# A change to a kernel

A Trainium2 kernel in raw Bass. Each change is traced through the code before it is run; then its result is given, and at the end why.

## The inputs

From the reference program:

~~~python
D_MODEL = 1024
BATCH = 1
SEQ = 256
DEPTH = 2
N_MIXERS = 2
N_HEADS = 16
HEAD_DIM = D_MODEL // N_HEADS
BLOCK_Q = 128
POOL_WINDOWS = (2, 4, 8, 16)
N_POOL_GROUPS = len(POOL_WINDOWS)
POOL_GROUP = D_MODEL // N_POOL_GROUPS
D_FF = 2816
PLE_DIM = 256
EPS = 1e-6
CHUNK = 64
Q_BLOCK = 128
ROPE_THETA = 10000.0
LN_EPS = 1e-5
RMS_EPS = 1e-6
DN_ALPHA = (2 * DEPTH) ** 0.25
DN_BETA = (8 * DEPTH) ** -0.25
N_MLA = (DEPTH + 1) // 2
N_DSA = DEPTH // 2
MLA_HEADS = 8
MLA_NOPE = 128
MLA_ROPE = 64
MLA_V = 128
MLA_Q_RANK = 384
MLA_KV_RANK = 256
MLA_IN = MLA_Q_RANK + MLA_KV_RANK + MLA_ROPE
DSA_HEADS = 8
DSA_HEAD_DIM = D_MODEL // DSA_HEADS
IDX_HEADS = 8
IDX_DIM = 64
DSA_TOPK_MAX = 256
DSA_HD = DSA_HEADS * DSA_HEAD_DIM
DSA_IN = 3 * DSA_HD + IDX_HEADS * IDX_DIM + IDX_DIM + IDX_HEADS
PEER_HEADS = 8
PEER_NKEYS = 128
PEER_EXPERTS = PEER_NKEYS * PEER_NKEYS
PEER_QDIM = 256
PEER_TOPK = 16
PEER_TOK_BLOCK = 128
_drawn_inputs = setup_inputs
def setup_inputs(seed=0):
    out = dict(first_inputs(seed))
    for name, value in second_inputs(seed + 1).items():
        if name != "x":
            out[name + "_2"] = value
    return out
def setup_inputs(seed=0):
    import zlib
    import numpy as np
    out = dict(_drawn_inputs(seed))
    spreads = {}
    factors = {'q_norm': 3.008,
     'k_norm': 3.19,
     'norm_ple': 3.528,
     'mla_q_norm_2': 8.0,
     'mla_kv_norm_2': 8.0}
    for name, (base, spread) in spreads.items():
        noise = np.random.default_rng([zlib.crc32(name.encode()), seed]).standard_normal(out[name].shape)
        drawn = base * np.exp(spread * noise) if base else spread * noise
        out[name] = __import__('jax').numpy.asarray(drawn.astype(out[name].dtype))
    for name, factor in factors.items():
        out[name] = (out[name] * factor).astype(out[name].dtype)
    return out
~~~

## The kernel

This version passes the check below. Parts that the changes do not touch are left out, as marked.

~~~python
import numpy as np
from contextlib import ExitStack, contextmanager
import concourse.bass as bass
from concourse import mybir
F32 = mybir.dt.float32
F32R = mybir.dt.float32r
U32 = mybir.dt.uint32
ALU = mybir.AluOpType
ACT = mybir.ActivationFunctionType
AX_X = mybir.AxisListType.X
P = 128
# ... lines 12 to 17 stand in the diff
FC = D_FF // P
HEADS, HD = 16, 64
WINDOWS = (2, 4, 8, 16)
EPS, LN_EPS = 1e-6, 1e-5
ALPHA = (2 * DEPTH) ** 0.25
# ... lines 23 to 26 left out
NK = 128
K16 = 16
UNIT = 1024
RAW, SPLIT = 6, 4
# ... lines 31 to 37 left out
IDENT, IOTA, HALF, ONE, QG, KG, G_MLA = 0, 128, 256, 257, 258, 259, 260
G_NORM = 265
G_LN = G_NORM + 8 * KD
N_CONST = G_LN + 2 * DEPTH * 2 * KD
ARENA = NK * T
A_Q, A_K, A_V, A_QT, A_KT = 0, 2048, 4096, 6144, 8192
# ... lines 44 to 47 left out
A_XN, A_SQ = 28672, 30720
A_POOLC, A_SCALE = 10240, 12288
# ... lines 50 to 77 left out
    at = 0
    for part, count in unit_plan():
# ... lines 80 to 85 left out
DOWN_1, UP_1 = unit_at("down", 1), unit_at("up", 1)
# ... lines 87 to 93 stand in the diff
ROW_RING, DIAG_RING, GROUP = 9, 8, 2
# ... lines 95 to 113 left out
class Tally:
    def __init__(self, eng, start=()):
        self.eng, self.at, self.step, self.i = eng, dict(start), {}, None
# ... lines 117 to 119 left out
    def after(self, sem, n=1):
        self.at[sem.name] = self.at.get(sem.name, 0) + n
        return self.value(sem)
    skip = after
# ... lines 124 to 126 left out
        self.step = {s.name: n for s, n in steps}
# ... lines 128 to 134 left out
        self.i, self.step = None, {}
def program(nc, stream, x_in_dram, consts, stickc, poolc, scalec, ropec, lnc, subkeys, out):
    with ExitStack() as ctx:
# ... lines 138 to 140 left out
        arena = ctx.enter_context(nc.sbuf_tensor("arena", [P, ARENA], F32))
# ... lines 142 to 153 left out
        def sem(name):
            return ctx.enter_context(nc.semaphore(name))
        x = sb("x", [P, TB, D])
        w_hi = sb("w_hi", [P, SPLIT, UNIT], F32R)
        cst = sb("cst", [P, N_CONST])
        zero = sb("zero", [1, P], F32R)
        small = sb("small", [P, 96])
# ... lines 161 to 165 left out
        ps = ctx.enter_context(nc.psum_tensor("ps", [P, 8, 512], F32))
        landed = [sem(f"landed{s}") for s in range(RAW)]
# ... lines 168 to 180 stand in the diff
        turned = sem("turned")
# ... lines 182 to 225 left out
        relay_out = [sem(f"relay_out{s}") for s in range(RELAY_OUT)]
        relay_turned = sem("relay_turned")
# ... lines 228 to 237 left out
        ident = cst[:, IDENT:IDENT + P]
        iota = cst[:, IOTA:IOTA + P]
        def area(at, n):
            return arena[:, at:at + n]
        def tok(at, n):
            return area(at, TB * n).rearrange("p (b n) -> p b n", b=TB)
        def blk(at, n, w=T):
# ... lines 245 to 251 stand in the diff
        silu, prod = blk(A_FFN, 2), blk(A_FFN + 2 * T, 2)
        keep = arena[:, :].rearrange("p (c t) -> p c t", t=T)
        stay, logw = blk(A_STAY, HEADS, PAIR), blk(A_LOGW, HEADS, PAIR)
        sigma = tok(A_Q, D)
        ln_g, ln_b = pad[:, 0:D], pad[:, D:2 * D]
        N_PAIRS = HEADS // 2
        near = pad[:, 0:HOT * 4 * NK].rearrange("p (s n) -> p s n", n=NK)
        gate_cells = nc.dram_tensor("gate_cells", [NK * NK * T, 1], F32)
        token = sb("token", [P, TB])
        cell, experts = hot[:, 0, :].bitcast(U32), hot[:, 1, :]
        both_rows = nc.dram_tensor("both_rows", [NK * NK, 2 * D], F32)
# ... lines 263 to 268 stand in the diff
            u = Q_EARLY + n
            return [] if n % 2 or u >= 2 * H2 else [v for v in (u, u + 1) if v < 2 * H2]
# ... lines 271 to 290 stand in the diff
                pool.tensor_tensor(small[:, dst:dst + n], small[:, src:src + n],
                                   cst[:, HALF:HALF + 1].broadcast_to([P, n]), ALU.pow).then_inc(rstd_ready, 1)
# ... lines 293 to 300 stand in the diff
                    s = (first + n) % RELAY_IN
                    if n >= RELAY_IN:
                        pool.wait_ge(relay_turned, first + n - RELAY_IN + 1)
                    pool.dma_start(area(A_RELAY_IN + UNIT * s, UNIT),
                                   stream[DOWN_1 + first + n]).then_inc(relay_in[s], 16)
                for n in range(RELAY_IN):
                    load(n)
                for n in range(PER_FFN):
                    s = (first + n) % RELAY_OUT
                    pool.wait_ge(relay_turned, first + n + 1)
                    for a in range(4):
                        rows = both_rows[P * (first + n):P * (first + n) + P, T * a:T * a + T]
                        pool.dma_start(rows.rearrange("(c r) k -> r c k", r=32),
                                       arena[32 * a:32 * a + 32, A_RELAY_OUT + UNIT * s:A_RELAY_OUT + UNIT * s + UNIT]
# ... lines 315 to 322 stand in the diff
                for n in range(half * part, half * part + half):
# ... lines 324 to 334 left out
            def load_gates(copies):
                rows = gate_cells.rearrange("(c i t) o -> c i (t o)", c=NK, i=NK)
                for b in range(TB):
                    pool.wait_ge(scattered[b], 16 * PICKS // TB)
                for c in range(NK):
                    if c >= GATE_RING:
                        pool.wait_ge(weighted, c - GATE_RING + 1)
                    pool.dma_start(hot[:, c % GATE_RING, :], rows[c]).then_inc(gates_in[c % GATE_RING], 16)
                    copy_up(copies[len(copies) * c // NK:len(copies) * (c + 1) // NK])
            def copy_up(units):
                for n in units:
                    if n >= 2:
                        pool.wait_ge(up_copied[n % 2], 16 * (n // 2))
                    pool.dma_start(both_rows[P * n:P * n + P, D:2 * D], stream[UP_1 + n]).then_inc(up_copied[n % 2], 16)
# ... lines 349 to 371 left out
            for i in range(DEPTH):
                norm()
                relay(2 * i)
                x_changed()
                norm()
                if i == 0:
                    pool.dma_start(area(A_STICKC, STICK_COLS), stickc).then_inc(stick_in, 16)
                else:
                    pool.dma_start(area(A_POOLC, 2048), poolc).then_inc(pool_in, 16)
                    pool.dma_start(area(A_SCALE, D), scalec).then_inc(pool_in, 16)
                if i == 0:
                    power(32, 64, 32)
                    power(32, 64, 32)
                    pool.wait_ge(stick_in, t.after(stick_in, 16))
                    stick_breaking()
                x_changed()
                norm()
                relay(2 * i + 1)
                x_changed()
                norm()
                if i == 0:
                    pool.wait_ge(blank_ready, 1)
                blank(i)
                x_changed()
            for i in range(DEPTH):
                at = M_ROPE if i == 0 else S_ROPE
                pool.dma_start(area(at, ROPE_COLS), ropec).then_inc(rope_in, 16)
                pool.dma_start(pad[:, :], lnc[2 * i]).then_inc(ln_in, 16)
# ... lines 400 to 402 left out
                else:
# ... lines 404 to 421 stand in the diff
            units = [0]
            def step(ins):
                ins.then_inc(act_step, 1)
                act.wait_ge(act_step, t.after(act_step))
            def split(n=1):
                for _ in range(n):
                    u = units[0]
                    units[0] += 1
                    act.wait_ge(landed[u % RAW], t.after(landed[u % RAW], 16))
                    free = t.after(unit_used)
                    if u >= SPLIT:
                        act.wait_ge(unit_used, free)
# ... lines 434 to 449 stand in the diff
                    if gain is None:
                        ins = act.activation(act_hi[:, 2 * b:2 * b + 2, :], ps[:, 4 + b, :], ACT.Copy)
                    else:
                        for k in (2 * b, 2 * b + 1):
                            ins = act.activation(act_hi[:, k, :], ps[:, 4 + b, (k % 2) * T:(k % 2) * T + T],
                                                 ACT.Copy, scale=cst[:, gain + k:gain + k + 1])
                    ins.then_inc(turned_hi, 1)
            def turned_ln(n):
                for b in range(4):
                    act.wait_ge(turned, t.after(turned))
# ... lines 460 to 466 left out
            def keep_turned(dst, banks, gain=1.0):
                for n, b in enumerate(banks):
                    act.wait_ge(turned, t.after(turned))
                    act.activation(dst[:, 512 * n:512 * n + 512], ps[:, b, :], ACT.Copy,
                                   scale=gain).then_inc(turned_kept, 1)
            def product_done():
                act.wait_ge(unit_used, t.value(unit_used))
            def keep_acc(dst, s, n=D, func=ACT.Copy):
                product_done()
# ... lines 476 to 497 stand in the diff
                    group = range(first, first + STICK_GROUP)
# ... lines 499 to 504 left out
                    for p in group:
                        m = ln[:, 2 * (p % 4):2 * (p % 4) + 2, :]
                        act.activation(m, m, ACT.Ln, bias=cst[:, ONE:ONE + 1]).then_inc(ln_done, 1)
# ... lines 508 to 517 left out
            def attention(sm_at, pt_at):
                sm, pT = blk(sm_at, H2, PAIR), blk(pt_at, H2, PAIR)
                for n in range(H2 + 2):
                    if n < H2:
                        act.wait_ge(max_ready, t.after(max_ready))
                        for b, (lo, hi) in enumerate(((0, P), (P, PAIR))):
                            ins = act.activation(sm[:, n, lo:hi], sm[:, n, lo:hi], ACT.Exp,
                                                 bias=stats[:, 2 * n + b:2 * n + b + 1],
                                                 accum_out=stats[:, 16 + 2 * n + b:17 + 2 * n + b])
# ... lines 527 to 532 left out
            def layer_norm():
                for b in range(TB):
                    act.wait_ge(mean_ready, t.after(mean_ready))
                    act.activation(sq[:, b, :], x[:, b, :], ACT.Square,
                                   bias=small[:, 12 + b:13 + b],
                                   accum_out=small[:, 10 + b:11 + b]).then_inc(stat_ready, 1)
            def exp_gates(n, at):
                act.wait_ge(best_ready, t.after(best_ready))
                e = gates[:, at:at + K16]
                act.activation(e, e, ACT.Exp, bias=stats[:, n:n + 1],
                               accum_out=stats[:, 16 + n:17 + n]).then_inc(gates_exp, 1)
# ... lines 544 to 549 left out
            def gathered():
# ... lines 551 to 569 left out
                for n in range(ITEMS):
# ... lines 571 to 584 left out
                    if n + 2 < ITEMS:
# ... lines 586 to 602 stand in the diff
                    split(KD)
                    keep_acc(v_tok, 0)
# ... lines 605 to 626 stand in the diff
                    c_tok = tok(M_C, 704)
                    split(KD)
                    product_done()
                    for b in range(TB):
                        ins = act.activation(c_tok[:, b, :], acc(0, 704)[:, b, :], ACT.Copy)
                    ins.then_inc(acc_kept, 1)
                    act.wait_ge(acc_kept, KEPT_MLA)
                    for c, (lo, hi) in enumerate(((0, Q_RANK), (Q_RANK, Q_RANK + KV_RANK))):
                        for b in range(TB):
                            ins = act.activation(sq[:, b, lo:hi], c_tok[:, b, lo:hi], ACT.Square,
                                                 accum_out=small[:, 8 + 2 * c + b:9 + 2 * c + b])
                    ins.then_inc(stat_ready, 1)
                    for b in range(3):
                        act.wait_ge(turned, t.after(turned))
# ... lines 641 to 730 left out
        def _(dve):
            t = Tally(dve)
            units = [0]
            relayed = [0]
            def step(ins):
                ins.then_inc(dve_step, 1)
                dve.wait_ge(dve_step, t.after(dve_step))
            def split(n=1):
                for _ in range(n):
                    u = units[0]
                    units[0] += 1
                    dve.wait_ge(hi_done, t.after(hi_done))
                    dve.tensor_tensor(w_lo[:, u % RAW, :], raw[:, u % RAW, :],
# ... lines 744 to 753 stand in the diff
                    if gain is None:
# ... lines 755 to 762 left out
            def low_with_gain(k, src, gain):
                return dve.scalar_tensor_tensor(act_lo[:, k, :], src, cst[:, gain + k:gain + k + 1],
                                                act_hi[:, k, :].bitcast(F32), ALU.mult, ALU.subtract)
            def turned_ln():
                for b in range(4):
# ... lines 768 to 785 stand in the diff
                    if n >= RELAY_OUT:
                        dve.wait_ge(relay_out[n % RELAY_OUT], 64 * (n // RELAY_OUT))
                    dve.transpose(area(A_RELAY_OUT + UNIT * (n % RELAY_OUT), UNIT)
                                  .rearrange("p (c k s) -> p c k s", c=4, k=KD),
                                  area(A_RELAY_IN + UNIT * (n % RELAY_IN), UNIT)
                                  .rearrange("p (k c r) -> p c k r", k=KD, c=4)).then_inc(relay_turned, 1)
                def relays(c):
# ... lines 793 to 816 stand in the diff
                flat = rows.rearrange("p b n -> p (b n)")
                sqf = sq.rearrange("p b n -> p (b n)")
                step(dve.tensor_tensor(sqf, flat, flat, ALU.mult))
                split()
                step(dve.tensor_reduce(small[:, 32:64], sqf.rearrange("p (h d) -> p h d", d=HD), AX_X, ALU.add))
                dve.tensor_scalar(small[:, 32:64], small[:, 32:64], scale, eps, ALU.mult,
                                  ALU.add).then_inc(var_ready, 1)
                split(4)
                dve.wait_ge(rstd_ready, t.after(rstd_ready))
                heads = flat.rearrange("p (h d) -> p h d", d=HD)
                dve.tensor_tensor(heads, heads, small[:, 64:96].unsqueeze(2).broadcast_to([P, 32, HD]),
                                  ALU.mult).then_inc(rows_ready, 1)
# ... lines 829 to 833 left out
            def stick_breaking():
# ... lines 835 to 840 left out
                for p in range(N_PAIRS):
# ... lines 842 to 846 left out
                    dve.scalar_tensor_tensor(soft[:, s, :], z, 0.0, ln[:, r, :], ALU.max,
                                             ALU.add).then_inc(soft_done, 1)
# ... lines 849 to 896 left out
            def layer_norm(rows=False):
# ... lines 898 to 901 left out
                for b in range(TB):
                    step(dve.scalar_tensor_tensor(x[:, b, :], x[:, b, :], ALPHA, acc(0)[:, b, :], ALU.mult,
                                                  ALU.add, accum_out=small[:, 8 + b:9 + b]))
                    dve.tensor_scalar(small[:, 12 + b:13 + b], small[:, 8 + b:9 + b], -1.0 / D, None,
# ... lines 906 to 915 stand in the diff
                dve.wait_ge(ln_in, t.after(ln_in, 16))
                for b in range(TB):
                    xb = x[:, b, :]
                    step(dve.tensor_tensor(xb, xb, ln_g, ALU.mult))
# ... lines 920 to 930 stand in the diff
                    head_norm(k_tok, 1.0 / HD, EPS)
# ... lines 932 to 964 stand in the diff
                    split(KD)
                    dve.wait_ge(acc_kept, t.after(acc_kept))
                    dve.wait_ge(rope_in, t.after(rope_in, 16))
# ... lines 968 to 973 left out
                    dve.wait_ge(stat_ready, t.after(stat_ready))
                    dve.tensor_scalar(small[:, 0:2], small[:, 8:10], 1.0 / Q_RANK, EPS, ALU.mult, ALU.add)
                    dve.tensor_scalar(small[:, 2:4], small[:, 10:12], 1.0 / KV_RANK, EPS, ALU.mult,
                                      ALU.add).then_inc(var_ready, 1)
                    dve.wait_ge(rstd_ready, t.after(rstd_ready))
# ... lines 979 to 982 left out
                    ins.then_inc(rows_ready, 1)
# ... lines 984 to 990 left out
                    rope(heads_of(M_ROT, H2, ROPE), heads_of(M_QR, H2, ROPE), heads_of(M_RA, H2, ROPE),
                         heads_of(M_RB, H2, ROPE), tables, 32).then_inc(rows_ready, 1)
# ... lines 993 to 997 left out
                else:
# ... lines 999 to 1037 left out
                    rope(heads_of(S_KROT, H2, P), heads_of(A_K, H2, P), heads_of(S_RA, H2, P),
                         heads_of(S_RB, H2, P), wide, 64).then_inc(rows_ready, 1)
# ... lines 1040 to 1047 left out
                    t.skip(acc_kept)
                    step(dve.tensor_scalar(sel, work, TAKEN / 2, NEG, ALU.is_gt, ALU.mult))
                    attention(S_SM, sel, P ** -0.5)
# ... lines 1051 to 1056 stand in the diff
                eq = pad[:, X_P0:X_P0 + 2 * T].rearrange("p (k a) -> p k a", a=K16)
# ... lines 1058 to 1108 left out
                def decode(n):
                    step(dve.tensor_tensor(eq, i16.unsqueeze(1).broadcast_to([P, 2 * K16, K16]),
                                           ab_f.unsqueeze(2).broadcast_to([P, 2 * K16, K16]), ALU.is_equal))
                    for f in range(2):
                        half = eq[:, K16 * f:K16 * f + K16, :]
# ... lines 1114 to 1130 left out
                def merge(n, half):
                    mine, h, b = picks_of(n), n // TB, n % TB
                    first = slice(column(b), column(b) + K16 * h)
# ... lines 1134 to 1150 left out
                    if half and h:
                        dve.tensor_tensor(weights[:, mine], gates[:, mine], sums, ALU.add).then_inc(value_ready, 1)
# ... lines 1153 to 1160 left out
                def rows_gathered():
                    def weigh(g):
                        dve.wait_ge(gelu_done, g + 1)
# ... lines 1164 to 1170 stand in the diff
                    step(ins)
                    def dot(p, b):
                        dve.wait_ge(row_in[p % ROW_RING], 16 * (p // ROW_RING + 1))
                        dve.scalar_tensor_tensor(
                            row[:, p % ROW_RING, 0:D], row[:, p % ROW_RING, 0:D], 1.0, x_rows[:, b, :], ALU.mult, ALU.mult,
                            accum_out=dots[:, p:p + 1]).then_inc(dot_done, 1)
# ... lines 1177 to 1200 left out
                step(dve.scalar_tensor_tensor(p1[:, 0:P], ident, 1.0, iota, ALU.mult, ALU.mult,
                                              accum_out=token[:, 0:1]))
# ... lines 1203 to 1221 left out
                for c in range(NK - RING):
                    split()
                    if c + RING + 2 < NK:
                        weigh_chunk(c + RING + 2)
# ... lines 1226 to 1231 stand in the diff
            t = Tally(pe)
# ... lines 1233 to 1237 left out
            def mm3(dst, lhs, rhs, first, last, **kw):
                pe.matmul(dst, lhs[0], rhs[0], start=first, stop=False, **kw)
                pe.matmul(dst, lhs[0], rhs[1], start=False, stop=False, **kw)
                return pe.matmul(dst, lhs[1], rhs[0], start=False, stop=last, **kw)
            def w(s, lo, n):
# ... lines 1243 to 1249 stand in the diff
                    s = unit()
                    for b in range(TB):
                        lhs = a(at + k, P * b, P)
                        for lo in range(0, n, 512):
# ... lines 1254 to 1259 stand in the diff
            def turn(blocks, bank):
                for n, src in enumerate(blocks):
                    for b in range(TB):
                        ins = pe.transpose(ps[:, bank, T * n + P * b:T * n + P * b + P], src[:, b, :], ident)
                ins.then_inc(turned, 1)
# ... lines 1265 to 1284 stand in the diff
                              start=True, stop=False, skip_group_check=True)
            def ffn():
                def features(dst, fresh=False):
# ... lines 1288 to 1293 left out
                def gate_up(s, fresh=False):
                    features(ps[:, 4 + s, 0:T], fresh).then_inc(unit_used, 1)
                    features(ps[:, 4 + s, T:2 * T]).then_inc(unit_used, 1)
                def down(s, last=False):
                    pe.wait_ge(h_lo_ready, t.after(h_lo_ready))
# ... lines 1299 to 1307 stand in the diff
                with t.loop(5, [(lo_done, 12), (h_lo_ready, 4)]):
# ... lines 1309 to 1314 left out
            def stick_breaking():
# ... lines 1316 to 1318 left out
                pe.wait_ge(stick_in, 16)
# ... lines 1320 to 1390 left out
            pe.wait_ge(consts_in, 16)
            for i in range(DEPTH):
# ... lines 1393 to 1395 left out
                if i == 0:
# ... lines 1397 to 1401 left out
                    pe.wait_ge(rows_ready, t.after(rows_ready))
                    turn_rows(q_tok, range(4, 8))
                    pe.wait_ge(acc_kept, t.after(acc_kept))
# ... lines 1405 to 1411 stand in the diff
                    pe.wait_ge(pool_in, t.after(pool_in, 32))
                    mats = area(A_POOLC, 2048).rearrange("p (g b t) -> p g b t", g=4, b=TB)
                    for bank in range(4):
                        for n in range(2):
                            c = slice(P * (2 * bank + n), P * (2 * bank + n) + P)
                            dst = ps[:, 4 + bank, T * n:T * n + T]
# ... lines 1418 to 1420 left out
                        ins.then_inc(turned, 1)
                    pe.wait_ge(act_ready, t.after(act_ready, 4))
                    s0, s1 = unit(), unit()
                    for b in range(TB):
                        for g in range(4):
# ... lines 1426 to 1431 stand in the diff
                norm()
                rows(0, KD)
                sp_, s0, s1 = unit(), unit(), unit()
# ... lines 1435 to 1448 stand in the diff
                if i == 0:
                    c_tok, krd = tok(M_C, 704), tok(M_KRD, P)
                    rows(0, KD, 704)
                    pe.wait_ge(rows_ready, t.after(rows_ready))
# ... lines 1453 to 1610 left out
def _columns(w, chunk=P):
# ... lines 1612 to 1627 left out
        order = [("g", 0), ("u", 0)]
# ... lines 1629 to 1689 left out
def _shape_tables():
# ... lines 1691 to 1704 left out
    for at, dim in ((0, ROPE), (512, P)):
        inv = np.float32(10000.0) ** (-np.arange(0, dim, 2, dtype=np.float32) / np.float32(dim))
        ang = np.arange(T, dtype=np.float32)[:, None] * inv[None, :].astype(np.float32)
        half = dim // 2
# ... lines 1709 to 1711 left out
    chunk = np.arange(T) // 64
# ... lines 1713 to 1741 left out
~~~

## The check

Each version is built for the chip and then run in the instruction-level simulator with its race detector on. The run must end, and the outputs must be finite and agree with the reference within bounds. A version can fail by a data race, a semaphore race, a deadlock, NaN or inf, wrong values, a read of memory that it has not written, or a refusal by the build. The simulator fills memory that was never written with NaN and refuses most reads of bytes that still belong to an earlier tile.

## Change 1, to the kernel above

~~~diff
--- before.py
+++ after.py
@@ -12,6 +12,8 @@
 D = 1024
 T = 256
 TB = T // P
+HALVES = 2
+PARTS = TB * HALVES
 KD = D // P
 DEPTH = 2
 D_FF = 2816
@@ -87,7 +89,7 @@
 N_MAIN = DOWN_1
 RELAY_IN, RELAY_OUT = 6, 6
 A_RELAY_IN, A_RELAY_OUT = 0, 6144
-RELAY_PLAN = [2] + [2, 1] * 9 + [1, 2] + [0]
+RELAY_PLAN = [2] + [2, 1] * 10 + [0]
 PER_FFN = sum(RELAY_PLAN)
 ITEMS = TB * H2
 PICKS = ITEMS * K16
@@ -168,13 +170,15 @@
         hi_done = sem("hi_done")
         lo_done = sem("lo_done")
         unit_used = sem("unit_used")
-        x_in, consts_in, stick_in, pool_in, rope_in, ln_in, subkeys_in = (
-            sem(n) for n in ("x_in", "consts_in", "stick_in", "pool_in", "rope_in", "ln_in", "subkeys_in"))
+        x_in = [sem(f"x_in{b}") for b in range(TB)]
+        consts_in, stick_in, pool_in, rope_in, ln_in, subkeys_in = (
+            sem(n) for n in ("consts_in", "stick_in", "pool_in", "rope_in", "ln_in", "subkeys_in"))
         act_step = sem("act_step")
         dve_step = sem("dve_step")
         x_ready = sem("x_ready")
         stat_ready = sem("stat_ready")
         mean_ready = sem("mean_ready")
+        part_done = sem("part_done")
         var_ready = sem("var_ready")
         rstd_ready = sem("rstd_ready")
         rows_ready = sem("rows_ready")
@@ -245,7 +249,7 @@
             return area(at, n * w).rearrange("p (k t) -> p k t", k=n)
         def acc(s, n=D):
             return ps[:, 4 * s:4 * s + 4, :].rearrange("p (b h) c -> p b (h c)", b=TB)[:, :, 0:n]
-        diag, sq = tok(A_XN, P), tok(A_SQ, D)
+        sq = tok(A_SQ, D)
         xT = blk(A_XN, KD)
         q_tok, k_tok, v_tok = tok(A_Q, D), tok(A_K, D), tok(A_V, D)
         qT, kT = blk(A_QT, KD), blk(A_KT, KD)
@@ -263,6 +267,8 @@
         index = area(E_INDEX, PICKS).bitcast(U32)
         dots, gelus, gates, weights = (hot[:, n, :] for n in range(4))
         diags, row = blk(E_DIAG, DIAG_RING, NK), blk(E_ROWS, ROW_RING, 2 * D)
+        def half(h):
+            return slice(D // HALVES * h, D // HALVES * h + D // HALVES)
         def column(n):
             return PICKS // TB * (n % TB) + K16 * (n // TB)
         def item_units(n):
@@ -271,20 +277,21 @@
         block = ctx.enter_context(nc.Block())
         @block.sync
         def _(sp):
-            sp.dma_start(x[:, :, :], x_in_dram.rearrange("(b p) d -> p b d", b=TB)).then_inc(x_in, 16)
+            for b in range(TB):
+                sp.dma_start(x[:, b, :], x_in_dram[P * b:P * b + P, :]).then_inc(x_in[b], 16)
+            sp.dma_start(cst[:, :], consts).then_inc(consts_in, 16)
             for u in range(RAW):
                 sp.dma_start(raw[:, u, :], stream[u]).then_inc(landed[u], 16)
             with sp.Fori(1, -(-N_MAIN // RAW)) as i:
                 for s in range(RAW):
                     sp.wait_ge(unit_used, i * RAW + (s - RAW + 1))
                     sp.dma_start(raw[:, s, :], stream[i * RAW + s]).then_inc(landed[s], 16)
-            sp.wait_ge(x_ready, TB * (4 * DEPTH + 2 * DEPTH))
+            sp.wait_ge(x_ready, PARTS * 4 * DEPTH + TB * 2 * DEPTH)
             sp.dma_start(out.rearrange("(b p) d -> p b d", b=TB), x[:, :, :]).then_inc(out_done, 16)
             sp.wait_ge(out_done, 16)
         @block.gpsimd
         def _(pool):
             t = Tally(pool)
-            pool.dma_start(cst[:, :], consts).then_inc(consts_in, 16)
             pool.wait_ge(consts_in, 16)
             def power(src, dst, n):
                 pool.wait_ge(var_ready, t.after(var_ready))
@@ -293,8 +300,8 @@
             def norm():
                 for b in range(TB):
                     power(b, 16 + b, 1)
-            def x_changed():
-                pool.wait_ge(x_ready, t.after(x_ready, TB))
+            def x_changed(n=PARTS):
+                pool.wait_ge(x_ready, t.after(x_ready, n))
             def relay(f):
                 first = f * PER_FFN
                 def load(n):
@@ -315,8 +322,6 @@
                                        .rearrange("r (c k) -> r c k", c=4)).then_inc(relay_out[s], 16)
                     if n + RELAY_IN < PER_FFN:
                         load(n + RELAY_IN)
-                for s in range(RELAY_OUT):
-                    pool.wait_ge(relay_out[s], 64 * len(range(s, first + PER_FFN, RELAY_OUT)))
             def blank(part):
                 cells = gate_cells.rearrange("(n p f) o -> n p (f o)", p=P, f=4 * T)
                 half = NK * NK * T // (P * 4 * T) // DEPTH
@@ -404,18 +409,18 @@
                     copy_up(range(COPIES_MLA + COPIES_UP, NK))
                 norm()
                 pool.dma_start(area(E_SK, 2048), subkeys[i]).then_inc(subkeys_in, 16)
-                x_changed()
+                x_changed(TB)
                 if i == 1:
                     gather()
                     pool.dma_start(pad[:, :], lnc[2 * i + 1]).then_inc(ln_in, 16)
                     norm()
-                    x_changed()
+                    x_changed(TB)
                     continue
                 scatter_gates()
                 pool.dma_start(pad[:, :], lnc[2 * i + 1]).then_inc(ln_in, 16)
                 load_gates(range(COPIES_MLA, COPIES_MLA + COPIES_UP))
                 norm()
-                x_changed()
+                x_changed(TB)
         @block.scalar
         def _(act):
             t = Tally(act, {unit_used.name: -SPLIT})
@@ -434,16 +439,16 @@
                     act.activation(w_hi[:, u % SPLIT, :], raw[:, u % RAW, :], ACT.Copy).then_inc(hi_done, 1)
             def unit_steps(n):
                 return [(landed[s], 16 * n // RAW) for s in range(RAW)] + [(unit_used, n)]
-            def squares(pending=0, first=False):
+            def squares(first=False):
                 for b in range(TB):
-                    if first:
-                        act.wait_ge(x_in, 16)
-                    else:
-                        act.wait_ge(x_ready, t.after(x_ready))
-                    act.activation(sq[:, b, :], x[:, b, :], ACT.Square,
-                                   accum_out=small[:, 8 + b:9 + b]).then_inc(stat_ready, 1)
-                    if b < pending:
-                        split()
+                    for h in range(HALVES):
+                        if first:
+                            act.wait_ge(x_in[b], 16)
+                        else:
+                            act.wait_ge(x_ready, t.after(x_ready))
+                        n = 8 + HALVES * b + h
+                        act.activation(sq[:, b, half(h)], x[:, b, half(h)], ACT.Square,
+                                       accum_out=small[:, n:n + 1]).then_inc(stat_ready, 1)
             def turned_high(gain=None, banks=4):
                 for b in range(banks):
                     act.wait_ge(turned, t.after(turned))
@@ -476,22 +481,29 @@
                 for b in range(TB):
                     ins = act.activation(dst[:, b, :], acc(s, n)[:, b, :], func)
                 ins.then_inc(acc_kept, 1)
-            def norm(g, pending=0, first=False):
-                squares(pending, first)
+            def relayed(f):
+                for s in range(RELAY_OUT):
+                    act.wait_ge(relay_out[s], 64 * len(range(s, (f + 1) * PER_FFN, RELAY_OUT)))
+            def norm(g, pending, first=False):
+                squares(first)
+                split()
+                if first:
+                    act.wait_ge(consts_in, 16)
                 turned_high(G_NORM + KD * g)
+                split(pending - 1)
             def ffn():
-                def chunk(s, units_after=1):
+                def chunk(s, units_after=1, last=False):
                     act.wait_ge(unit_used, t.value(unit_used) + units_after)
                     act.activation(silu[:, s, :], ps[:, 4 + s, 0:T], ACT.Silu).then_inc(silu_done, 1)
                     split()
                     act.wait_ge(h_ready, t.after(h_ready))
                     act.activation(h_hi[:, s, :], prod[:, s, :], ACT.Copy).then_inc(h_hi_ready, 1)
-                    split(2)
+                    split(1 if last else 2)
                 chunk(0, 2)
                 with t.loop(5, [(h_ready, 4)] + unit_steps(12)):
                     for j in range(4):
                         chunk((j + 1) % 2)
-                chunk(1)
+                chunk(1, last=True)
             def stick_breaking():
                 ln = blk(A_LN, 8, PAIR)
                 for first in range(0, N_PAIRS, STICK_GROUP):
@@ -586,17 +598,12 @@
                         exp_gates(n + 2, K16 * (n + 2))
                 diagonals(PICKS // GROUP - 1)
             for i in range(DEPTH):
-                if i == 0:
-                    squares(0, True)
-                    split(SPLIT)
-                    act.wait_ge(consts_in, 16)
-                    turned_high(G_NORM)
-                else:
-                    norm(4 * i, 2)
+                norm(4 * i, SPLIT if i == 0 else 3, i == 0)
                 ffn()
-                norm(4 * i + 1)
+                norm(4 * i + 1, 1)
                 if i == 0:
                     split(KD)
+                    relayed(2 * i)
                     keep_acc(q_tok, 0)
                     split(KD)
                     keep_acc(k_tok, 1)
@@ -605,22 +612,23 @@
                     keep_turned(area(A_QT, 2048), range(4, 8), cst[:, QG:QG + 1])
                     keep_turned(area(A_KT, 2048), range(4), cst[:, KG:KG + 1])
                     stick_breaking()
-                    split(KD)
+                    split(KD - 1)
                 else:
                     split(KD)
+                    relayed(2 * i)
                     keep_acc(q_tok, 0)
                     turned_high()
-                    split()
-                norm(4 * i + 2, i)
+                norm(4 * i + 2, 1 + i)
                 ffn()
-                norm(4 * i + 3)
+                norm(4 * i + 3, 1)
                 split(KD)
+                relayed(2 * i + 1)
                 keep_acc(sigma, 0, D, ACT.Sigmoid)
-                split(1 if i == 0 else 3)
-            t.skip(x_ready, TB)
+            t.skip(x_ready, PARTS)
             for i in range(DEPTH):
                 if i == 0:
                     turned_high()
+                    split(3)
                 else:
                     turned_ln(1)
                 if i == 0:
@@ -744,10 +752,10 @@
                                       w_hi[:, u % SPLIT, :].bitcast(F32), ALU.subtract).then_inc(lo_done, 1)
             def product_done(pending=0):
                 dve.wait_ge(unit_used, t.at[hi_done.name] + pending - SPLIT)
-            def variance(b, at, eps):
-                dve.wait_ge(stat_ready, t.after(stat_ready))
-                dve.tensor_scalar(small[:, b:b + 1], small[:, at + b:at + b + 1], 1.0 / D, eps, ALU.mult,
+            def inverse_root(b, squares, eps):
+                dve.tensor_scalar(small[:, b:b + 1], squares, 1.0 / D, eps, ALU.mult,
                                   ALU.add).then_inc(var_ready, 1)
+                dve.wait_ge(rstd_ready, t.after(rstd_ready))
             def turned_low(gain=None):
                 for b in range(4):
                     dve.wait_ge(turned_hi, t.after(turned_hi))
@@ -768,18 +776,26 @@
                     dve.wait_ge(turned_hi, t.after(turned_hi))
                     dve.tensor_tensor(act_lo[:, 2 * b:2 * b + 2, :], xT[:, 2 * b:2 * b + 2, :],
                                       act_hi[:, 2 * b:2 * b + 2, :].bitcast(F32), ALU.subtract).then_inc(act_ready, 1)
-            def norm(g, pending=0, late=0):
+            def norm(g, pending, first=False):
                 for b in range(TB):
-                    variance(b, 8, EPS)
-                    if b == 0 and pending == 1:
-                        split()
-                    dve.wait_ge(rstd_ready, t.after(rstd_ready))
-                    dve.tensor_scalar(diag[:, b, :], ident, small[:, 16 + b:17 + b], None,
-                                      ALU.mult).then_inc(rows_ready, 1)
-                    if b < pending and pending > 1:
-                        split()
-                split(max(0, pending - TB) + late)
+                    dve.wait_ge(stat_ready, t.after(stat_ready, HALVES))
+                    at = 8 + HALVES * b
+                    step(dve.tensor_tensor(small[:, at:at + 1], small[:, at:at + 1], small[:, at + 1:at + 2], ALU.add))
+                    inverse_root(b, small[:, at:at + 1], EPS)
+                    for h in range(HALVES):
+                        dve.tensor_scalar(sq[:, b, half(h)], x[:, b, half(h)], small[:, 16 + b:17 + b], None,
+                                          ALU.mult).then_inc(rows_ready, 1)
+                if first:
+                    dve.wait_ge(consts_in, 16)
+                    split()
                 turned_low(G_NORM + KD * g)
+                split(pending - first)
+            def part(n, pending):
+                if n < PARTS - 1:
+                    dve.wait_ge(part_done, t.after(part_done))
+                else:
+                    product_done(pending)
+                return n // HALVES, half(n % HALVES)
             def ffn():
                 def relay(n):
                     dve.wait_ge(relay_in[n % RELAY_IN], 16 * (n // RELAY_IN + 1))
@@ -793,24 +809,25 @@
                     for _ in range(RELAY_PLAN[c]):
                         relay(relayed[0])
                         relayed[0] += 1
-                def chunk(s, units_after=2):
+                def chunk(s, last=False):
                     dve.wait_ge(silu_done, t.after(silu_done))
                     dve.tensor_tensor(prod[:, s, :], silu[:, s, :], ps[:, 4 + s, T:2 * T],
                                       ALU.mult).then_inc(h_ready, 1)
-                    split()
+                    if not last:
+                        split()
                     dve.wait_ge(h_hi_ready, t.after(h_hi_ready))
                     dve.tensor_tensor(h_lo[:, s, :], prod[:, s, :], h_hi[:, s, :].bitcast(F32),
                                       ALU.subtract).then_inc(h_lo_ready, 1)
-                    split(units_after)
+                    split(1 if last else 2)
                 chunk(0)
                 relays(0)
                 for c in range(1, FC - 1):
                     chunk(c % 2)
                     relays(c)
-                chunk(1, 1)
-                product_done(1)
-                for b in range(TB):
-                    dve.scalar_tensor_tensor(x[:, b, :], acc(0)[:, b, :], 0.5, x[:, b, :], ALU.mult,
+                chunk(1, True)
+                for n in range(PARTS):
+                    b, c = part(n, 2)
+                    dve.scalar_tensor_tensor(x[:, b, c], acc(0)[:, b, c], 0.5, x[:, b, c], ALU.mult,
                                              ALU.add).then_inc(x_ready, 1)
             def head_norm(rows, scale, eps):
                 dve.wait_ge(acc_kept, t.after(acc_kept))
@@ -906,10 +923,8 @@
                                       ALU.mult).then_inc(mean_ready, 1)
                 dve.wait_ge(mean_ready, t.after(mean_ready, TB))
                 for b in range(TB):
-                    variance(b, 10, LN_EPS)
-                    if b == 0 and not rows:
-                        split()
-                    dve.wait_ge(rstd_ready, t.after(rstd_ready))
+                    dve.wait_ge(stat_ready, t.after(stat_ready))
+                    inverse_root(b, small[:, 10 + b:11 + b], LN_EPS)
                     dve.tensor_scalar(x[:, b, :], x[:, b, :], small[:, 12 + b:13 + b], small[:, 16 + b:17 + b],
                                       ALU.add, ALU.mult).then_inc(rows_ready, 1)
             def finish_x():
@@ -920,11 +935,10 @@
                     dve.tensor_tensor(xb, xb, ln_b, ALU.add).then_inc(x_ready, 1)
             step(dve.memset(zero[:, :].bitcast(F32), 0.0))
             dve.memset(hot[:, :, :], 0.0).then_inc(blank_ready, 1)
-            dve.wait_ge(consts_in, 16)
             for i in range(DEPTH):
-                norm(4 * i, 3 * i, SPLIT * (1 - i))
+                norm(4 * i, SPLIT if i == 0 else 3, i == 0)
                 ffn()
-                norm(4 * i + 1, 1)
+                norm(4 * i + 1, 2)
                 if i == 0:
                     split(KD)
                     head_norm(q_tok, 1.0, HD * EPS)
@@ -932,33 +946,34 @@
                     t.skip(acc_kept)
                     stick_breaking()
                     split(KD - 1)
-                    product_done(1)
-                    for b in range(TB):
-                        dve.tensor_tensor(x[:, b, :], acc(0)[:, b, :], x[:, b, :], ALU.add).then_inc(x_ready, 1)
+                    for n in range(PARTS):
+                        b, c = part(n, 1)
+                        dve.tensor_tensor(x[:, b, c], acc(0)[:, b, c], x[:, b, c], ALU.add).then_inc(x_ready, 1)
                 else:
                     split(KD)
                     t.skip(acc_kept)
                     turned_low()
                     dve.wait_ge(pool_in, t.after(pool_in, 32))
-                    product_done(2)
-                    for b in range(TB):
-                        step(dve.tensor_tensor(sq[:, b, :], acc(0)[:, b, :], area(A_SCALE, D), ALU.mult))
-                        dve.tensor_tensor(x[:, b, :], sq[:, b, :], x[:, b, :], ALU.add).then_inc(x_ready, 1)
-                norm(4 * i + 2, i + 1)
+                    for n in range(PARTS):
+                        b, c = part(n, 2)
+                        step(dve.tensor_tensor(sq[:, b, c], acc(0)[:, b, c], area(A_SCALE, D)[:, c], ALU.mult))
+                        dve.tensor_tensor(x[:, b, c], sq[:, b, c], x[:, b, c], ALU.add).then_inc(x_ready, 1)
+                norm(4 * i + 2, 1 + i)
                 ffn()
-                norm(4 * i + 3, 1)
+                norm(4 * i + 3, 2)
                 split(KD)
                 dve.wait_ge(acc_kept, t.after(acc_kept))
-                product_done(3)
-                for b in range(TB):
-                    step(dve.tensor_tensor(sq[:, b, :], acc(1)[:, b, :], sigma[:, b, :], ALU.mult))
-                    dve.tensor_tensor(x[:, b, :], sq[:, b, :], x[:, b, :], ALU.add).then_inc(x_ready, 1)
-            split(3)
+                for n in range(PARTS):
+                    b, c = part(n, 3)
+                    step(dve.tensor_tensor(sq[:, b, c], acc(1)[:, b, c], sigma[:, b, c], ALU.mult))
+                    dve.tensor_tensor(x[:, b, c], sq[:, b, c], x[:, b, c], ALU.add).then_inc(x_ready, 1)
             for i in range(DEPTH):
                 if i == 0:
                     turned_low()
+                    split(3)
                 else:
                     turned_ln()
+                    split()
                     finish_x()
                 if i == 0:
                     c_tok = tok(M_C, 704)
@@ -1051,6 +1066,7 @@
                 split(KD - 1)
                 layer_norm()
                 turned_ln()
+                split()
                 finish_x()
                 p1 = pad[:, X_P1:X_P1 + T]
                 ca, cb = pad[:, X_CA:X_CA + T], pad[:, X_CB:X_CB + T]
@@ -1164,7 +1180,7 @@
                         c = slice(GROUP * g, GROUP * g + GROUP)
                         dve.tensor_tensor(weights[:, c], gelus[:, c], gates[:, c], ALU.mult).then_inc(weight_ready, 1)
                     x_rows = tok(E_XP, D)
-                    dve.wait_ge(x_ready, TB * (4 * DEPTH + 3))
+                    dve.wait_ge(x_ready, PARTS * 4 * DEPTH + TB * 3)
                     for b in range(TB):
                         ins = dve.tensor_copy(x_rows[:, b, :].rearrange("p (a k s) -> p a k s", a=4, k=KD),
                                               x[:, b, :].rearrange("p (k a s) -> p a k s", k=KD, a=4))
@@ -1226,6 +1242,7 @@
                     chunk_low(c + RING)
                 split(RING - 1)
                 layer_norm()
+                split()
             finish_x()
         @block.tensor
         def _(pe):
@@ -1243,7 +1260,7 @@
                 return w_hi[:, s % SPLIT, lo:lo + n], w_lo[:, s % RAW, lo:lo + n]
             def a(k, lo=0, n=T):
                 return act_hi[:, k, lo:lo + n], act_lo[:, k, lo:lo + n]
-            def rows(set_, n_units, n=D, fresh=True, at=0, then={}):
+            def rows(set_, n_units, n=D, fresh=True, at=0, then={}, by_part=False):
                 for k in range(n_units):
                     if fresh and k % 2 == 0:
                         pe.wait_ge(act_ready, t.after(act_ready))
@@ -1254,6 +1271,8 @@
                             m = min(512, n - lo)
                             ins = mm3(ps[:, 4 * set_ + 2 * b + lo // 512, 0:m], lhs, w(s, lo, m), k == 0,
                                       k == n_units - 1)
+                            if by_part and k == n_units - 1 and (b, lo) != (TB - 1, 512):
+                                ins.then_inc(part_done, 1)
                     ins.then_inc(unit_used, 1)
                     if k in then:
                         then[k]()
@@ -1265,20 +1284,23 @@
             def turn_rows(src, banks):
                 for n, bank in enumerate(banks):
                     turn([src[:, :, P * k:P * k + P] for k in (2 * n, 2 * n + 1)], bank)
-            def turn_x(product=False):
+            def turn_x():
                 for b in range(TB):
                     pe.wait_ge(rows_ready, t.after(rows_ready))
                     for k in range(KD):
-                        dst = ps[:, 4 + k // 2, T * (k % 2) + P * b:T * (k % 2) + P * b + P]
-                        src = x[:, b, P * k:P * k + P]
-                        if product:
-                            ins = pe.matmul(dst, src, diag[:, b, :], start=True, stop=True)
-                        else:
-                            ins = pe.transpose(dst, src, ident)
+                        ins = pe.transpose(ps[:, 4 + k // 2, T * (k % 2) + P * b:T * (k % 2) + P * b + P],
+                                           x[:, b, P * k:P * k + P], ident)
                         if b == TB - 1 and k % 2:
                             ins.then_inc(turned, 1)
             def norm():
-                turn_x(True)
+                for b in range(TB):
+                    for k in range(KD):
+                        if k % (KD // HALVES) == 0:
+                            pe.wait_ge(rows_ready, t.after(rows_ready))
+                        ins = pe.transpose(ps[:, 4 + k // 2, T * (k % 2) + P * b:T * (k % 2) + P * b + P],
+                                           sq[:, b, P * k:P * k + P], ident)
+                        if b == TB - 1 and k % 2:
+                            ins.then_inc(turned, 1)
             def open_acc():
                 for b in range(4):
                     pe.matmul(ps[:, b, :], zero[0:1, :], zero[0:1, :].unsqueeze(1).broadcast_to([1, 4, P]),
@@ -1299,9 +1321,11 @@
                     slot = unit()
                     for b in range(TB):
                         lhs = h_hi[:, s, P * b:P * b + P], h_lo[:, s, P * b:P * b + P]
-                        for half in range(2):
-                            ins = mm3(ps[:, 2 * b + half, :], lhs, w(slot, 512 * half, 512), False, last,
+                        for h in range(HALVES):
+                            ins = mm3(ps[:, 2 * b + h, :], lhs, w(slot, 512 * h, 512), False, last,
                                       skip_group_check=True)
+                            if last and (b, h) != (TB - 1, HALVES - 1):
+                                ins.then_inc(part_done, 1)
                     ins.then_inc(unit_used, 1)
                 gate_up(0, True)
                 open_acc()
@@ -1405,7 +1429,7 @@
                     pe.wait_ge(rows_ready, t.after(rows_ready))
                     turn_rows(k_tok, range(4))
                     stick_breaking()
-                    rows(0, KD, fresh=False)
+                    rows(0, KD, fresh=False, by_part=True)
                 else:
                     rows(0, KD)
                     pe.wait_ge(acc_kept, t.after(acc_kept))
@@ -1426,6 +1450,8 @@
                             dst = ps[:, 2 * b + g // 2, T * (g % 2):T * (g % 2) + T]
                             mm3(dst, a(2 * g, P * b, P), w(s0, T * g, T), True, False)
                             ins = mm3(dst, a(2 * g + 1, P * b, P), w(s1, T * g, T), False, True)
+                            if g % 2 and (b, g) != (TB - 1, 3):
+                                ins.then_inc(part_done, 1)
                     ins.then_inc(unit_used, 2)
                 norm()
                 ffn()
@@ -1435,14 +1461,16 @@
                 for n, s in enumerate((s0, s1)):
                     for b in range(TB):
                         lhs = w(sp_, T * n + P * b, P)
-                        for half in range(2):
-                            ins = mm3(ps[:, 4 + 2 * b + half, :], lhs, w(s, 512 * half, 512), n == 0, n == 1)
+                        for h in range(HALVES):
+                            ins = mm3(ps[:, 4 + 2 * b + h, :], lhs, w(s, 512 * h, 512), n == 0, n == 1)
+                            if n and (b, h) != (TB - 1, HALVES - 1):
+                                ins.then_inc(part_done, 1)
                 ins.then_inc(unit_used, 3)
                 t.skip(acc_kept)
-            t.skip(x_ready, TB * (4 * DEPTH - 1))
+            t.skip(x_ready, PARTS * (4 * DEPTH - 1))
             for i in range(DEPTH):
                 if i == 0:
-                    pe.wait_ge(x_ready, t.after(x_ready, TB))
+                    pe.wait_ge(x_ready, t.after(x_ready, PARTS))
                     turn_rows(x, range(4, 8))
                 else:
                     turn_x()
~~~

### Trace

1. Hunks in order.
- Constants: HALVES=2, PARTS=4, new RELAY_PLAN.
- Semaphores: `x_in` becomes two, `part_done` is new. `diag` is removed and `half(h)` added.
- sync: per-block x loads, the `cst` load moves here, and the final `x_ready` total changes.
- pool: `x_changed(n)`, and the drain of `relay_out` at the end of `relay` is removed.
- ACT: `squares` by halves into small[8..11], `relayed(f)`, `norm`, last `chunk`, and moved splits around stick, pool and PLE.
- DVE: `inverse_root`, `norm` writes scaled rows into `sq`, `part`, ffn tail, x updates by part; the split leaves `layer_norm` and callers gain splits.
- PE: `part_done` increments, transposes of `sq` into banks 4..7, `x_ready` skips.

2. Relay plan: 2 + (2+1)*10 + 0 = 32. The old one was 2+27+3 = 32. Length is 1+20+1 = 22 = FC, and the code runs `relays(0)` to `relays(20)`. PER_FFN stays 32.

3. `x_ready`: each half-layer gives 4 increments, 4*4*2 = 32, and four LNs give 2 each, so 40. sync waits 4*8+2*4 = 40. `rows_gathered` waits 32+6 = 38, three LNs in. PE skips 28, then takes 4, giving 32.

4. Does any engine read `cst` early? PE and pool wait `consts_in`. ACT squares read only x and wait `x_in[b]`; ACT waits `consts_in` before `turned_high`. DVE's first norm uses x and `small[:, 16+b]`, then waits before `turned_low`. Every first use has its own wait.

5. Statistics: ACT writes small[8,9] for b=0 and [10,11] for b=1. DVE waits two `stat_ready`, adds with a `step`, writes small[b], and waits `rstd_ready` for small[16+b]. DVE then overwrites `sq[:, b, half]`, which ACT wrote before its `stat_ready`. PE waits one `rows_ready` per half, at k=0 and 4, four in all, matching DVE's four. Each transpose operand is an fp32 128-wide block with `ident`, and the output stays in one bank.

6. `part_done`: DVE takes three per product. PE gives three in ffn's last down, three for `by_part` rows at k=7, three in the pooled product (g=1 and 3 of b=0, g=1 of b=1), and three in the PLE product at n=1. Each increment is on the final matmul into bank 2b+h (4+2b+h in the PLE product), and the PE skill page says matmuls complete in program order. DVE then reads that bank while PE writes the next one, so banks do not collide.

7. Unit counts, with U units used and splits written ACT/DVE.
- Start: 4/4, U=0. ffn: ACT 21*3+2 = 65, so 69; DVE 21*3+1 = 64, so 68. U=66; `part(n, 2)` waits 68+2-4 = 66.
- norm(1): ACT +1, DVE +2, so 70/70. Stick ends 101/101, U=98; `part(n, 1)` waits 98. norm(2): 102/102.
- ffn: 167/166, U=164. norm(3): 168/168. After KD: 176/176; `part(n, 3)` waits 175 = 164+8+3. norm(4): 179/179.
- ffn: 244/243, U=241. norm(5): 245. KD: 253; pooled U=251, DVE waits 251. norm(6): 255/255.
- ffn: 320/319, then 321, then 329; U=328. `split(3)`: 332/332.
The old DVE code also reached 332 here: 4, 69, 70, 101, 102, 167, 168, 176, 179, 244, 245, 253, 255, 320, 321, 329, 332. All main-loop counts balance.

8. Second loop: are splits on DVE still equal to units? The old `layer_norm` held
`if b == 0 and not rows: split()`.
It ran once per unflagged call: in the middle of i=0, at the end of i=0 (`split(RING - 1)`, `layer_norm()`), and in the middle of i=1. That is three. New splits: mid i=0 after `turned_ln()`, end of i=0 after `layer_norm()`, then at the head of i=1
`turned_ln()` / `split()` / `finish_x()`,
and mid i=1. That is four.

9. Cross-check: the i=0 chunk section splits (128-RING)+(RING-1) = 127 times and needs 128. The end-of-loop `split()` is the 128th. The head-of-i=1 `split()` is therefore a 129th. If i=1 also reached the end block, old would be four and new five, still one extra. DVE's `turned_ln` body contains no split. ACT's matching call, `turned_ln(1)`, is untouched, and so are the other ACT splits in this loop except `split(3)`, which only moved.

10. Consequence: at the head of i=1 DVE waits `hi_done` for one unit beyond the lookahead. PE can use a unit because `act_lo` was already issued by `turned_ln`, so PE frees a slot, ACT fills it and this wait passes. From there DVE's tally is one too high. Any DVE `product_done` now asks for one extra used unit, which PE reaches only with the next activations. At the latest, DVE's last `split` waits for `hi_done` = units + 1. The old DVE total had to cover exactly the units whose low halves PE reads, and ACT never produces another. DVE stops for ever, so the final LN increments of `x_ready` never come and sync stays below 40. The LN lines that may hold an earlier stop are left out.

11. Removed drain of `relay_out`: its successor is ACT's `relayed(f)` before `keep_acc`. For f=2 the last relays are n=94 and 95, slots 4 and 5, arena 10240..12287. Pool then writes `area(A_POOLC, 2048)`, columns 10240..12287, after only `x_changed()` and `norm()`. DVE's relay waits for n=95 cover relay 89 only, and ACT's wait comes after `split(KD)`, not before pool's issue. Nothing printed orders the two DMAs except their shared queue, and the Trainium skill's DMA page says the same queue does not order completion. This is a genuine gap, though a whole x update and norm lie between them. Whether the detector takes shared issue as an order is not shown.
For f=1 and 3 the drain reaches pool through `acc_kept` and `x_ready`. A_STICKC is left out.

12. Weighing: the unordered POOLC write is met earlier in the program, but it depends on the detector's treatment of two DMAs of one queue. The extra DVE split is certain on every schedule and ends in a wait that no increment can meet. The forecast is a hang, with a data race as second candidate.

Verdict before the run: it deadlocks (chance of passing: 4 in 100).

### Result

The version failed with a data race.

~~~text
RaceCondition: Single-core race (core 0)
WRITE(arena) without proper synchronization with prior op READ(arena) that updates relay_out4 to 976, but this WRITE only waited on relay_out4 >= 960. Both are SDMA packets (numbered per (queue, engine) ring, over the whole run, in the order their producers registered them): prior is packets on SWDGE queue 0 (qPoolDynamic) engines 0,1,2,3,4,5,6,7,8,9,10,11,12,13,14,15 (#489 on engine 0); current is packets on SWDGE queue 0 (qPoolDynamic) engines 0,1,2,3,4,5,6,7,8,9,10,11,12,13,14,15 (#497 on engine 0): the two DMAs spray these bytes over their engines differently (or the simulator does not kno [cut]
Prior Instruction I-861 :  PL DMACopy wait:S[relay_turned]>=95 out=[dt.float32@both_rows_set+24641536:[[2048, 32], [65536, 4], [1, 256]]] in=[dt.float32@arena_set+10240:[[32768, 32], [256, 4], [1, 256]]] queue=qPoolDynamic mode=Copy oob_is_err=True cce_op=AluOpType.bypass single_packet=False ant_dge_precooked=False  update:S[relay_out4]+=16
Current Instruction I-875 :  PL DMACopy out=[dt.float32@arena_set+10240:[[32768, 128], [1, 2048]]] in=[dt.float32@in_pool_set:[[2048, 128], [1, 2048]]] queue=qPoolDynamic mode=Copy oob_is_err=True cce_op=AluOpType.bypass single_packet=False ant_dge_precooked=False  update:S[pool_in]+=16
~~~

## Why change 1 failed

Another version passed the same check. Against the failing version:

~~~diff
--- before.py
+++ after.py
@@ -322,6 +322,9 @@
                                        .rearrange("r (c k) -> r c k", c=4)).then_inc(relay_out[s], 16)
                     if n + RELAY_IN < PER_FFN:
                         load(n + RELAY_IN)
+            def relayed(f):
+                for s in range(RELAY_OUT):
+                    pool.wait_ge(relay_out[s], 64 * len(range(s, (f + 1) * PER_FFN, RELAY_OUT)))
             def blank(part):
                 cells = gate_cells.rearrange("(n p f) o -> n p (f o)", p=P, f=4 * T)
                 half = NK * NK * T // (P * 4 * T) // DEPTH
@@ -379,6 +382,7 @@
                 relay(2 * i)
                 x_changed()
                 norm()
+                relayed(2 * i)
                 if i == 0:
                     pool.dma_start(area(A_STICKC, STICK_COLS), stickc).then_inc(stick_in, 16)
                 else:
@@ -394,6 +398,7 @@
                 relay(2 * i + 1)
                 x_changed()
                 norm()
+                relayed(2 * i + 1)
                 if i == 0:
                     pool.wait_ge(blank_ready, 1)
                 blank(i)
@@ -1242,7 +1247,6 @@
                     chunk_low(c + RING)
                 split(RING - 1)
                 layer_norm()
-                split()
             finish_x()
         @block.tensor
         def _(pe):
~~~

The race is a write-after-read on `arena`. I-861 waits `relay_turned` >= 95, so it belongs to relay n = 94, slot 94 % 6 = 4. It reads from column 6144 + 4·1024 = 10240 into `both_rows`. Its increment takes `relay_out4` from 960 to 976, making it the first of that relay's four DMAs. I-875 is `pool.dma_start(area(A_POOLC, 2048), poolc)`, which writes columns 10240 to 12287: slots 4 and 5.

The change deleted the wait loop over `relay_out` at the end of `relay`, which protected this load in the passing kernel. What remains is DVE's wait before reusing slot 4, 64·(94 // 6) = 960, which reaches Pool through `relay_turned`. ACT's `relayed(2 * i)` stands after its `split(KD)` and does not gate Pool's issue.

The repair defines a Pool `relayed(f)` and calls `relayed(2 * i)` before the load. For slot 4 it waits 64·16 = 1024, all four DMAs of n = 94. That cures the fault.

The deciding rule is in the skill's DMA page and the message: a queue gives no order across the 16 engines, and the message says that these DMAs spray the bytes differently, or gives a second possibility that is cut off. Within one engine's queue earlier reads would be finished, but that does not cover this pair. A chip could store pool matrices in `both_rows`; the intervening x update and norm make it unlikely in time without forbidding it (not run).

The trace in hindsight. Step 12 went wrong. Step 11 had the exact pair, with slots 4 and 5, columns 10240..12287 and the missing wait. It also cited the rule that the same queue does not order completion. Yet it left open "Whether the detector takes shared issue as an order", and step 12 ranked the race below a hang. The rule and the two shapes settled it: I-861's source covers 32 partitions and the `poolc` load covers 128, so engine-by-engine order cannot be assumed. The load also comes at i = 1 of the first loop, long before the DVE surplus in the second loop.

The surplus in steps 8 and 9 agrees with the repair, which deletes the `split()` after the last `layer_norm()`; the passing version no longer has it. The hang of step 10 is not run. "Certain on every schedule" was too strong, since it rested on inferring the old total rather than on a traced final wait.

To carry over. When a drain of DMA completion semaphores moves to another engine, check every later DMA the old engine issues over those bytes. Sharing a queue does not replace the full completion count when the two transfers spread over the 16 engines differently.
